# A change to a kernel

A Trainium2 kernel in Tile for eight cores. Each change is traced through the code before it is run; then its result is given, and at the end why.

## The inputs

From the reference program:

~~~python
D_MODEL = 1024
BATCH = 1
SEQ = 1024
DEPTH = 2
N_MIXERS = 2
FOX_HEADS = 16
FOX_HEAD_DIM = D_MODEL // FOX_HEADS
Q_BLOCK = 128
SSM_D_INNER = 2 * D_MODEL
SSM_HEAD_DIM = 64
SSM_HEADS = SSM_D_INNER // SSM_HEAD_DIM
SSM_GROUPS = 8
SSM_HEADS_PER_GROUP = SSM_HEADS // SSM_GROUPS
SSM_STATE = 128
SSM_CONV = 4
SSM_CHUNK = 128
SSM_CONV_DIM = SSM_D_INNER + 2 * SSM_GROUPS * SSM_STATE
SSM_IN_DIM = SSM_D_INNER + SSM_CONV_DIM + SSM_HEADS
D_FF = 4 * D_MODEL
LN_EPS = 1e-5
RMS_EPS = 1e-5
kernel_name = 'hybrid_fox_ssd_sqrelu_deepnorm_adaln'
_drawn_inputs = setup_float32
def setup_float32(seed: int = 0) -> dict:
    key = jax.random.key(0)
    ks = jax.random.split(key, 24)
    n_a = (DEPTH + 1) // 2
    n_b = DEPTH // 2
    beta = (8.0 * DEPTH) ** -0.25
    f32 = jnp.float32
    def nrm(k, shape, fan_in, s=1.0):
        return jax.random.normal(k, shape, f32) * (s * fan_in ** -0.5)
    def small(k, shape, s=0.02):
        return jax.random.normal(k, shape, f32) * s
    dt0 = jnp.exp(jax.random.uniform(ks[17], (n_b, SSM_HEADS), f32, np.log(1e-3), np.log(1e-1)))
    dt_bias = dt0 + jnp.log(-jnp.expm1(-dt0))
    a_log = jnp.log(jax.random.uniform(ks[18], (n_b, SSM_HEADS), f32, 1.0, 16.0))
    return {
        'x': jax.random.normal(ks[0], (BATCH, SEQ, D_MODEL), f32),
        'c': jax.random.normal(ks[1], (BATCH, D_MODEL), f32),
        'ada_w': nrm(ks[2], (DEPTH, D_MODEL, 6 * D_MODEL), D_MODEL, 0.1),
        'ada_b': small(ks[3], (DEPTH, 6 * D_MODEL), 0.01),
        'ln_mix_g': 1.0 + small(ks[4], (DEPTH, D_MODEL)),
        'ln_mix_b': small(ks[5], (DEPTH, D_MODEL)),
        'ln_mlp_g': 1.0 + small(ks[6], (DEPTH, D_MODEL)),
        'ln_mlp_b': small(ks[7], (DEPTH, D_MODEL)),
        'mlp_w1': nrm(ks[8], (DEPTH, D_MODEL, D_FF), D_MODEL),
        'mlp_w2': nrm(ks[9], (DEPTH, D_FF, D_MODEL), D_FF, beta),
        'fox_w_in': nrm(ks[10], (n_a, D_MODEL, 3 * D_MODEL + FOX_HEADS), D_MODEL),
        'fox_b_f': 2.0 + small(ks[11], (n_a, FOX_HEADS), 0.1),
        'fox_w_o': nrm(ks[12], (n_a, D_MODEL, D_MODEL), D_MODEL, beta),
        'ssm_w_in': nrm(ks[13], (n_b, D_MODEL, SSM_IN_DIM), D_MODEL),
        'ssm_conv_w': nrm(ks[14], (n_b, SSM_CONV, SSM_CONV_DIM), SSM_CONV),
        'ssm_conv_b': small(ks[15], (n_b, SSM_CONV_DIM)),
        'ssm_dt_bias': dt_bias,
        'ssm_a_log': a_log,
        'ssm_d': 1.0 + small(ks[16], (n_b, SSM_HEADS)),
        'ssm_norm_w': 1.0 + small(ks[19], (n_b, SSM_D_INNER)),
        'ssm_w_out': nrm(ks[20], (n_b, SSM_D_INNER, D_MODEL), SSM_D_INNER, beta),
    }
def setup_float32(seed=0):
    import zlib
    import numpy as np
    out = dict(_drawn_inputs(seed))
    spreads = {}
    factors = {'ada_b': 3.74, 'fox_b_f': 5.192, 'ssm_conv_b': 5.975, 'ssm_d': 8.0, 'ssm_norm_w': 8.0}
    for name, (base, spread) in spreads.items():
        noise = np.random.default_rng([zlib.crc32(name.encode()), seed]).standard_normal(out[name].shape)
        drawn = base * np.exp(spread * noise) if base else spread * noise
        out[name] = __import__('jax').numpy.asarray(drawn.astype(out[name].dtype))
    for name, factor in factors.items():
        out[name] = (out[name] * factor).astype(out[name].dtype)
    return out
def setup_inputs():
    return {k: jnp.asarray(v).astype(jnp.bfloat16) for k, v in setup_float32(0).items()}
~~~

## The kernel

This version passes the check below. Parts that the changes do not touch are left out, as marked.

~~~python
from concourse.libnrt import PhysicalAddress, get_dma_mask_from_physical, logical_to_physical_core_id
from concourse import mybir
import concourse.bass as bass
F32 = mybir.dt.float32
BF = mybir.dt.bfloat16
A = mybir.AluOpType
ACT = mybir.ActivationFunctionType
X = mybir.AxisListType.X
NEG = -1.0e30
ALPHA = float(4.0 ** 0.25)
EPS = 1e-5
LOOK = 17
DEPTH = 3
WARM = 8
def input_shard_spec():
    return {}
def kernel(tc, ins, outs):
    nc = tc.nc
    G = [list(range(8))]
    nosync = mybir.DependencyInfo(mybir.DependencyClass.NoSync, mybir.DependencyReason.SCHED_ONLY)
    dep = mybir.DependencyInfo(mybir.DependencyClass.Sync, mybir.DependencyReason.DATA)
    pid_sp = nc.sync.partition_id()
    pid_v = nc.vector.partition_id()
    def bc(ap, shape):
        return ap.to_broadcast(shape)
    specs = []
    def colspecs(src, ncols, width=256):
        r = src.rearrange("(k p) n -> p k n", p=128)
        kk = r.shape[1]
        for c in range(0, ncols, width):
            for k0 in range(0, kk, 8):
                specs.append((r[:, k0:k0 + 8, c:c + width], 8, width))
    idx = {}
    def mark(name):
        idx[name] = len(specs)
    wsrc = ins["ssm_w_in"][0]
    mark("wo"); colspecs(ins["fox_w_o"][0], 1024)
    mark("w1_0"); colspecs(ins["mlp_w1"][0], 4096)
    mark("w2_0"); colspecs(ins["mlp_w2"][0], 1024)
    order = [8, 9, 10, 11, 0, 1, 2, 3, 4, 5, 6, 7, 12, 13, 14, 15]
    mark("wz"); colspecs(wsrc[:, 0:1024], 1024)
    mark("wx")
    for o in order:
        colspecs(wsrc[:, 2048 + o * 256:2304 + o * 256], 256)
    mark("wz2"); colspecs(wsrc[:, 1024:2048], 1024)
    mark("wout")
    for kc in range(2):
        colspecs(ins["ssm_w_out"][0][kc * 1024:(kc + 1) * 1024, :], 1024)
    mark("w1_1"); colspecs(ins["mlp_w1"][1], 4096)
    mark("w2_1"); colspecs(ins["mlp_w2"][1], 1024)
    from contextlib import ExitStack
    es = ExitStack()
    ET = mybir.EngineType
    with es:
        wpool = es.enter_context(tc.sbuf_pool(name="wring", bufs=19))
        cst = es.enter_context(tc.sbuf_pool(name="cst", bufs=1))
        lnp = es.enter_context(tc.sbuf_pool(name="lnp", bufs=1))
        hpool = es.enter_context(tc.sbuf_pool(name="hp", bufs=1))
        pp = es.enter_context(tc.psum_pool(name="ps", bufs=4))
        pp2 = es.enter_context(tc.psum_pool(name="ps2", bufs=2))
        def psA(dt=F32):
            return pp.tile([128, 512 if dt == F32 else 1024], dt, name="psA", tag="psA")
        def psB():
            return pp2.tile([128, 1024], F32, name="psB", tag="psB")
        wt = []
        winst = []
        def wchunk(i):
            while len(wt) < min(len(specs), i + LOOK):
                src, kk, wd = specs[len(wt)]
                t = wpool.tile([128, kk, wd], BF, name="w", tag="w")
                ins_ = nc.sync.dma_start(out=t[:], in_=src)
                if len(winst) >= DEPTH:
                    tc.add_manual_dep(ins_.ins, winst[-DEPTH].ins.name, dep, reason="pace")
                winst.append(ins_)
                wt.append(t)
            return wt[i]
        l0 = ExitStack()
        p0 = l0.enter_context(tc.sbuf_pool(name="l0", bufs=1))
        def load(out, in_, big=False):
            i_ = nc.sync.dma_start(out=out, in_=in_)
            if big:
                if len(winst) >= 2:
                    tc.add_manual_dep(i_.ins, winst[-2].ins.name, dep, reason="pace")
                winst.append(i_)
        c8 = cst.tile([8, 128], BF, name="c8")
        load(c8[:], ins["c"][0].rearrange("(k p) -> k p", p=128))
        aw1 = wpool.tile([128, 8, 256], BF, name="w", tag="w")
        load(aw1[:], ins["ada_w"][0].rearrange("(k p) n -> p k n", p=128)[:, :, bass.ds(pid_sp * 256, 256)], True)
        rowB = cst.tile([96, 128], BF, name="rowB")
        load(rowB[:], ins["ada_b"][:, :].rearrange("l (k p) -> (l k) p", p=128))
        fw = ins["fox_w_in"][0].rearrange("(k p) n -> p k n", p=128)
        xs_ = []
        def load_x(r):
            t = wpool.tile([128, 2, 1024], BF, name="w", tag="w")
            load(t[:], ins["x"][0][r * 256:(r + 1) * 256, :].rearrange("(j p) d -> p j d", p=128), True)
            xs_.extend([t[:, 0, :], t[:, 1, :]])
        wqk = wpool.tile([128, 8, 2, 128], BF, name="w", tag="w")
        wv = p0.tile([128, 8, 130], BF, name="wv")
# ... lines 99 to 101 left out
        bfb = cst.tile([128, 2], BF, name="bfb")
        load(bfb[:], ins["fox_b_f"][:, bass.ds(pid_sp * 2, 2)].to_broadcast([128, 2]))
        load_x(1)
        load_x(2)
# ... lines 106 to 109 left out
        rowL = cst.tile([64, 128], BF, name="rowL")
        for i, n in enumerate(["ln_mix_g", "ln_mix_b", "ln_mlp_g", "ln_mlp_b"]):
            load(rowL[i * 16:(i + 1) * 16, :], ins[n][:, :].rearrange("l (k p) -> (l k) p", p=128))
        for i in range(5):
            t = wpool.tile([128, 8, 256], BF, name="w", tag="w")
            l, base = (0, pid_sp * 512 + 2048 + i * 256) if i < 2 else (1, pid_sp * 768 + (i - 2) * 256)
            load(t[:], ins["ada_w"][l].rearrange("(k p) n -> p k n", p=128)[:, :, bass.ds(base, 256)], True)
            aw2.append(t)
        rowC = cst.tile([128, 128], BF, name="rowC")
        load(rowC[:], ins["ssm_conv_w"][0].rearrange("t (k p) -> (t k) p", p=128))
        normb = cst.tile([128, 2048], BF, name="normb")
        load(normb[:], ins["ssm_norm_w"][:, :].to_broadcast([128, 2048]))
        rowCb = cst.tile([32, 128], BF, name="rowCb")
        load(rowCb[:], ins["ssm_conv_b"][0].rearrange("(k p) -> k p", p=128))
        cbrow = cst.tile([1, 2048], BF, name="cbrow")
        load(cbrow[:], ins["ssm_conv_b"][:, 0:2048])
        dtbrow = cst.tile([1, 32], BF, name="dtbrow")
        load(dtbrow[:], ins["ssm_dt_bias"][:, :])
        alogb = cst.tile([128, 32], BF, name="alogb")
        load(alogb[:], ins["ssm_a_log"][:, :].to_broadcast([128, 32]))
        dskb = cst.tile([128, 32], BF, name="dskb")
        load(dskb[:], ins["ssm_d"][:, :].to_broadcast([128, 32]))
        wdt = cst.tile([128, 8, 32], BF, name="wdt")
        load(wdt[:], wsrc.rearrange("(k p) n -> p k n", p=128)[:, :, 6144:6176])
        es.enter_context(tc.manual_schedule(engines={ET.PE, ET.DVE, ET.Activation}))
        ident = cst.tile([128, 128], BF, name="ident")
        nc.vector.memset(ident[:], 1.0)
        nc.gpsimd.affine_select(out=ident[:], in_=ident[:], compare_op=A.is_equal, fill=0.0, base=0, pattern=[[-1, 128]], channel_multiplier=1)
        triu = cst.tile([128, 128], F32, name="triu")
        nc.vector.memset(triu[:], 1.0)
        nc.gpsimd.affine_select(out=triu[:], in_=triu[:], compare_op=A.is_ge, fill=0.0, base=0, pattern=[[1, 128]], channel_multiplier=-1)
        negqk = cst.tile([128, 128], BF, name="negqk")
        nc.vector.memset(negqk[:], 0.0)
        nc.gpsimd.affine_select(out=negqk[:], in_=negqk[:], compare_op=A.is_ge, fill=NEG, base=0, pattern=[[-1, 128]], channel_multiplier=1)
        negkq = cst.tile([128, 128], BF, name="negkq")
        nc.vector.memset(negkq[:], 0.0)
        nc.gpsimd.affine_select(out=negkq[:], in_=negkq[:], compare_op=A.is_ge, fill=NEG, base=0, pattern=[[1, 128]], channel_multiplier=-1)
        strict = cst.tile([128, 128], BF, name="strict")
        nc.vector.memset(strict[:], 1.0)
        nc.gpsimd.affine_select(out=strict[:], in_=strict[:], compare_op=A.is_gt, fill=0.0, base=0, pattern=[[-1, 128]], channel_multiplier=1)
        onesf = cst.tile([128, 128], F32, name="onesf")
        nc.vector.memset(onesf[:], 1.0)
        onesb = cst.tile([128, 128], BF, name="onesb")
        nc.vector.memset(onesb[:], 1.0)
        onesd = cst.tile([128, 128], BF, name="onesd")
        nc.vector.memset(onesd[:], 1.0 / 1024.0)
        dum = cst.tile([128, 1], F32, name="dum")
        nc.vector.memset(dum[:], 1.0)
        nc.scalar.activation(dum[:], dum[:], ACT.Silu)
        trim1 = cst.tile([128, 128], F32, name="trim1")
        nc.gpsimd.tensor_scalar(out=trim1[:], in0=triu[:], scalar1=-1.0, scalar2=None, op0=A.add)
        triub = cst.tile([128, 128], BF, name="triub")
        nc.vector.tensor_copy(triub[:], triu[:])
        seg0 = cst.tile([128, 2, 8], F32, name="seg0")
        nc.vector.memset(seg0[:], 1.0)
        nc.vector.memset(seg0[:, :, 0:1], 0.0)
        epst = cst.tile([128, 1], F32, name="epst")
# ... lines 167 to 169 left out
        cond = cst.tile([128, 8], BF, name="cond")
# ... lines 171 to 180 left out
        m1 = cst.tile([128, 2], F32, name="m1")
        nc.vector.tensor_copy(m1[:], m1ps[:, 0:2])
        modT = cst.tile([128, 96], F32, name="modT")
        nc.vector.tensor_copy(modT[:], bT[:, 0:96])
        m1g = cst.tile([128, 8, 2], F32, name="m1g")
# ... lines 186 to 188 left out
        xT = p0.tile([128, 8, 1024], BF, name="xT")
        def xtr(r):
            tp = psA(BF)
            for k in range(8):
                nc.tensor.transpose(tp[:, k * 128:(k + 1) * 128], xs_[r][:, k * 128:(k + 1) * 128], ident[:])
            src = tp[:].rearrange("p (k t) -> p k t", k=8)
            if r % 2 == 0:
                nc.vector.tensor_copy(xT[:, :, r * 128:(r + 1) * 128], src)
            else:
                nc.scalar.copy(xT[:, :, r * 128:(r + 1) * 128], src)
        for i in range(10):
# ... lines 200 to 202 left out
        mod1 = cst.tile([128, 16], F32, name="mod1")
        nc.vector.tensor_tensor(out=mod1[:], in0=m1g[:].rearrange("p r j -> p (r j)"), in1=modT[:, 0:16], op=A.add)
        sc1 = cst.tile([128, 8], F32, name="sc1")
        nc.vector.tensor_scalar(out=sc1[:], in0=mod1[:, 8:16], scalar1=1.0, scalar2=None, op0=A.add)
        shb = cst.tile([128, 8], BF, name="shb")
        nc.vector.tensor_copy(shb[:], mod1[:, 0:8])
        wqks = p0.tile([128, 8, 2, 128], BF, name="wqks")
        wvs = p0.tile([128, 8, 130], BF, name="wvs")
        for k in range(8):
            if k < 5:
                nc.vector.tensor_scalar(out=wvs[:, k, :], in0=wv[:, k, :], scalar1=sc1[:, k:k + 1], scalar2=None, op0=A.mult)
            else:
                nc.scalar.activation(wvs[:, k, :], wv[:, k, :], ACT.Copy, scale=sc1[:, k:k + 1])
        vbps = psA()
        for k in range(8):
            nc.tensor.matmul(vbps[:, 0:130], bc(shb[:, k:k + 1], [128, 128]), wv[:, k, :], start=(k == 0), stop=(k == 7))
        vb = p0.tile([128, 130], F32, name="vb")
        nc.vector.tensor_copy(vb[:], vbps[:, 0:130])
        nc.vector.tensor_tensor(out=vb[:, 128:130], in0=vb[:, 128:130], in1=bfb[:], op=A.add)
        va = p0.tile([128, 8, 2, 65], BF, name="va")
        nc.gpsimd.memset(va[:], 1.0)
        ff = p0.tile([128, 2, 8], F32, name="ff")
        kst = p0.tile([128, 16, 64], BF, name="kst")
        qst = p0.tile([128, 16, 64], BF, name="qst")
# ... lines 227 to 229 left out
        qa = p0.tile([128, 2, 1024], BF, name="qa")
        ka = p0.tile([128, 2, 1024], BF, name="ka")
        nc.gpsimd.memset(qa[64:96, :, :], 1.0)
        nc.gpsimd.memset(qa[96:128, :, :], 0.0)
        def vproj(r0, n):
            ps = psA()
            for r in range(n):
                for k in range(8):
                    nc.tensor.matmul(ps[:, r * 130:(r + 1) * 130], xT[:, k, (r0 + r) * 128:(r0 + r + 1) * 128], wvs[:, k, :], start=(r == 0 and k == 0), stop=(r == n - 1 and k == 7))
            pv = ps[:, 0:n * 130].rearrange("p (r c) -> p r c", c=130)
            nc.vector.tensor_tensor(out=ff[:, :, r0:r0 + n].rearrange("p h r -> p r h"), in0=pv[:, :, 128:130], in1=bc(vb[:, 128:130].unsqueeze(1), [128, n, 2]), op=A.add)
            for h in range(2):
                nc.vector.tensor_tensor(out=va[:, r0:r0 + n, h, 0:64], in0=pv[:, :, h * 64:(h + 1) * 64],
                                        in1=bc(vb[:, h * 64:(h + 1) * 64].unsqueeze(1), [128, n, 64]), op=A.add)
        xtr(2)
        xtr(3)
# ... lines 246 to 256 left out
        bqk = p0.tile([128, 2], F32, name="bqk")
        nc.vector.tensor_copy(bqk[:], bps[:, 0:2])
        for j in range(2):
            for k in range(8):
                eng = nc.gpsimd if k >= 5 else nc.vector
                eng.tensor_scalar(out=wqks[:, k, j, :], in0=wqk[:, k, j, :], scalar1=sc1[:, k:k + 1], scalar2=None, op0=A.mult)
        vproj(6, 2)
        def qkproj(hf, j):
# ... lines 265 to 268 left out
            for h in range(2):
                hs = slice(h * 64, (h + 1) * 64)
                if j == 0:
                    nc.vector.tensor_scalar(out=qa[0:64, h, sl], in0=ps[hs, :], scalar1=bqk[hs, 0:1], scalar2=0.125, op0=A.add, op1=A.mult)
                elif hf == 1 and h == 1:
                    nc.vector.tensor_scalar(out=ka[0:64, h, sl], in0=ps[hs, :], scalar1=bqk[hs, 1:2], scalar2=None, op0=A.add)
                else:
                    nc.scalar.activation(ka[0:64, h, sl], ps[hs, :], ACT.Identity, bias=bqk[hs, 1:2])
        lf = p0.tile([128, 16], F32, name="lf")
# ... lines 278 to 280 left out
        inc = p0.tile([128, 16], F32, name="inc")
        nc.vector.tensor_tensor_scan(out=inc[:], data0=seg0[:].rearrange("p h b -> p (h b)"), data1=lf[:], initial=0.0, op0=A.mult, op1=A.add)
        qkproj(0, 1)
        cps = psA()
        nc.tensor.matmul(cps[:, 0:16], trim1[:], lf[:], start=True, stop=False)
        nc.tensor.matmul(cps[:, 0:16], onesf[:], inc[:], start=False, stop=True)
        ncum = p0.tile([128, 16], F32, name="ncum")
# ... lines 288 to 293 left out
        for h in range(2):
# ... lines 295 to 297 left out
            if h == 0:
                nc.vector.tensor_copy(ka[64:128, h, :], rp[0:64, :])
            else:
                nc.scalar.copy(ka[64:128, h, :], rp[0:64, :])
        pid_g = nc.gpsimd.partition_id()
        xres = lnp.tile([128, 8, 128], F32, name="xres", tag="xres")
        nc.gpsimd.tensor_scalar(out=xres[:], in0=xT[:, :, bass.ds(pid_g * 128, 128)], scalar1=ALPHA, scalar2=None, op0=A.mult)
        sendo = p0.tile([128, 8, 128], BF, name="sendo")
        recvo = p0.tile([128, 8, 128], BF, name="recvo")
        PTs = {}
        def p1t(qb, h):
            w = (qb + 1) * 128
            ps = psA() if qb == 3 else psB()
            lh = qa[:, h, qb * 128:(qb + 1) * 128]
            for c0 in range(0, w, 512):
                c1 = min(c0 + 512, w)
                last = c1 == w
                nc.tensor.matmul(ps[:, c0:c1], lh, ka[:, h, c0:c1], start=True, stop=not last)
                if last:
                    nc.tensor.matmul(ps[:, w - 128:w], ident[:], negqk[:], start=False, stop=True)
            nc.vector.tensor_reduce(out=qst[:, qb * 2 + h, 32:33], in_=ps[:, 0:w], axis=X, op=A.max, negate=True)
        def maxrow(Q):
            rp = psA(BF)
            for h in range(2):
                for i in range(2):
                    j = h * 2 + i
                    nc.tensor.transpose(rp[0:64, j * 128:(j + 1) * 128], qst[:, (2 * Q + i) * 2 + h, :], ident[:])
            nc.scalar.copy(qa[64:128, :, Q * 256:(Q + 1) * 256], rp[0:64, 0:512].rearrange("p (h t) -> p h t", h=2))
        def p2t(Q, kb):
            if kb == 0:
                PTs[Q] = p0.tile([128, 8, 2, 256], BF, name="PT", tag="PT", bufs=2)
            PT = PTs[Q]
            o0 = 128 if kb == 2 * Q + 1 else 0
            dg = kb >= 2 * Q
            ps = psA()
            for h in range(2):
                nc.tensor.matmul(ps[:, h * 256 + o0:(h + 1) * 256], ka[:, h, kb * 128:(kb + 1) * 128], qa[:, h, Q * 256 + o0:(Q + 1) * 256], start=(h == 0), stop=(h == 1 and not dg))
                if dg:
                    nc.tensor.matmul(ps[:, h * 256 + o0:h * 256 + o0 + 128], ident[:], negkq[:], start=False, stop=(h == 1))
            nc.scalar.activation(PT[:, kb, :, o0:256], ps[:].rearrange("p (h t) -> p h t", h=2)[:, :, o0:256], ACT.Exp)
        def pav(Q):
            PT = PTs[Q]
# ... lines 340 to 346 left out
            rc = p0.tile([128, 4, 1], F32, name="rc", tag="rc", bufs=2)
            nc.vector.reciprocal(rc[:], pov[:, :, 64:65])
            orow = p0.tile([128, 4, 64], BF, name="orow", tag="orow", bufs=2)
# ... lines 350 to 352 left out
        def ptr(Q):
            orow = orows[Q]
            tp = psA(BF)
            for i in range(2):
                nc.tensor.transpose(tp[:, i * 128:(i + 1) * 128], orow[:, i * 2:i * 2 + 2, :].rearrange("p h d -> p (h d)"), ident[:])
            nc.vector.tensor_copy(sendo[:, 2 * Q:2 * Q + 2, :].rearrange("p s t -> p (s t)"), tp[:, 0:256])
        mod = cst.tile([128, 96], F32, name="mod")
        def modpart(j0, n, c0, name):
            ps = psA()
            for j in range(n):
                for k in range(8):
                    nc.tensor.matmul(ps[:, j:j + 1], aw2[(j0 + j) // 2][:, k, ((j0 + j) % 2) * 128:((j0 + j) % 2 + 1) * 128], cond[:, k:k + 1], start=(k == 0), stop=(k == 7))
            m2 = cst.tile([128, n], F32, name="m2" + name)
            nc.vector.tensor_copy(m2[:], ps[:, 0:n])
            m2g = cst.tile([128, 8, n], F32, name="m2g" + name)
            with tc.collective(replica_groups=G, shared_outs=[m2g[:]], sems=1) as cc:
                cc.remote_dma_broadcast_einops(m2g[:], m2[:], remote_sem=cc.sems[0], repeat="R p f -> S p R f")
                cc.wait_inc(cc.sems[0], 16, acquire=[m2g[:]])
            nc.gpsimd.tensor_tensor(out=mod[:, c0:c0 + 8 * n].rearrange("p (r j) -> p r j", r=8), in0=m2g[:], in1=modT[:, c0:c0 + 8 * n].rearrange("p (r j) -> p r j", r=8), op=A.add)
        gate = {}
        gateb = cst.tile([128, 8], BF, name="gateb")
        lnc = {}
        def lnconst(l, wi):
            gcol = 48 * l + (16 if wi == 0 else 40)
            g1 = cst.tile([128, 8], F32, name=f"gate{l}{wi}")
            nc.gpsimd.tensor_scalar(out=g1[:], in0=mod[:, gcol:gcol + 8], scalar1=1.0, scalar2=None, op0=A.add)
            gate[l, wi] = g1
            gg = lnT[:, wi * 32 + l * 8: wi * 32 + l * 8 + 8]
            bb = lnT[:, wi * 32 + 16 + l * 8: wi * 32 + 16 + l * 8 + 8]
            if (l, wi) == (1, 1):
                nc.gpsimd.tensor_copy(gateb[:], g1[:])
                return
            shc, scc = (48 * l + 24, 48 * l + 32) if wi == 0 else (48, 56)
            At = cst.tile([128, 8], F32, name=f"A{l}{wi}")
            Bt = cst.tile([128, 8], F32, name=f"B{l}{wi}")
            ga = cst.tile([128, 8], F32, name=f"ga{l}{wi}")
            ba = cst.tile([128, 8], F32, name=f"ba{l}{wi}")
            nc.gpsimd.tensor_scalar(out=Bt[:], in0=mod[:, scc:scc + 8], scalar1=1.0, scalar2=None, op0=A.add)
            nc.gpsimd.tensor_tensor(out=At[:], in0=Bt[:], in1=gg, op=A.mult)
            nc.gpsimd.tensor_tensor(out=Bt[:], in0=Bt[:], in1=bb, op=A.mult)
            nc.gpsimd.tensor_tensor(out=Bt[:], in0=Bt[:], in1=mod[:, shc:shc + 8], op=A.add)
            nc.gpsimd.tensor_scalar(out=ga[:], in0=gg, scalar1=ALPHA, scalar2=None, op0=A.mult)
            nc.gpsimd.tensor_scalar(out=ba[:], in0=bb, scalar1=ALPHA, scalar2=None, op0=A.mult)
            lnc[l, wi] = (At, Bt, ga, ba)
        def seq(text):
            for w in text.split():
                if w[0] == "a":
                    p1t(int(w[1]), int(w[2]))
                elif w[0] == "b":
                    p2t(int(w[1]), int(w[2]))
                elif w[0] == "t":
                    ptr(int(w[1]))
                elif w[0] == "m":
                    maxrow(int(w[1]))
                else:
                    pav(int(w[1]))
        seq("a20 a21 a30 a31")
# ... lines 410 to 413 left out
        lnT = cst.tile([128, 64], F32, name="lnT")
# ... lines 415 to 418 left out
        aex = cst.tile([128, 32], F32, name="aex")
# ... lines 420 to 423 left out
        def stat(rs, st, b):
            nc.tensor.matmul(st[:, 0:256], onesd[:], rs[:, b].rearrange("p j t -> p (j t)"), start=(b == 0), stop=(b == 7))
        def proj_res(name, kk, rhs_of, g, xr):
            rs = lnp.tile([128, 8, 2, 128], BF, name="rs", tag="rs")
            st = psB()
            per = kk // 8
            for cg in range(4):
                for bb in range(2):
                    b = cg * 2 + bb
                    ps = psA()
                    for kc in range(per):
                        w = wchunk(idx[name] + cg * per + kc)
                        for k in range(8):
                            nc.tensor.matmul(ps[:, 0:128], w[:, k, bb * 128:(bb + 1) * 128], rhs_of(kc * 8 + k),
                                             start=(kc == 0 and k == 0), stop=(kc == per - 1 and k == 7))
                    nc.vector.scalar_tensor_tensor(out=rs[:, b, 0, :], in0=ps[:, 0:128], scalar=g[:, b:b + 1], in1=xr[:, b, :], op0=A.mult, op1=A.add)
                    nc.scalar.activation(rs[:, b, 1, :], rs[:, b, 0, :], ACT.Square)
                    if b == 3:
# ... lines 442 to 446 left out
        def warm(rs):
            ps = psA()
            for i in range(WARM):
                nc.tensor.matmul(ps[:], ident[:], rs[:, 0:2].rearrange("p b j t -> p (b j t)"), start=True, stop=True)
        def norm(rs, st, c, out, off=0, hsend=None):
            warm(rs)
            msq = lnp.tile([128, 128], F32, name="msq")
            mean = lnp.tile([128, 1, 128], F32, name="mean")
            rstd = lnp.tile([128, 1, 128], F32, name="rstd")
# ... lines 456 to 459 left out
            xh = lnp.tile([128, 8, 128], BF, name="xh", tag="xh")
            if hsend is not None:
                t3 = lnp.tile([128, 8, 3], F32, name="t3")
                nc.vector.tensor_tensor(out=t3[:], in0=rs[:, :, 0, 125:128], in1=bc(mean[:, :, 125:128], [128, 8, 3]), op=A.subtract)
            t = lnp.tile([128, 2, 128], F32, name="lnt", tag="lnt", bufs=2)
            nc.vector.tensor_tensor(out=t[:], in0=rs[:, 0:2, 0, :], in1=bc(mean[:], [128, 2, 128]), op=A.subtract)
            if hsend is not None:
                nc.vector.tensor_tensor(out=t3[:], in0=t3[:], in1=bc(rstd[:, :, 125:128], [128, 8, 3]), op=A.mult)
                nc.vector.tensor_tensor(out=t3[:], in0=t3[:], in1=bc(c[0][:].unsqueeze(2), [128, 8, 3]), op=A.mult)
                nc.vector.tensor_tensor(out=hsend[:].rearrange("p (k t) -> p k t", k=8), in0=t3[:], in1=bc(c[1][:].unsqueeze(2), [128, 8, 3]), op=A.add)
            def aff(b, dve):
                if dve:
                    nc.vector.tensor_scalar(out=out[:, b, off:off + 128], in0=xh[:, b, :], scalar1=c[0][:, b:b + 1], scalar2=c[1][:, b:b + 1], op0=A.mult, op1=A.add)
                else:
                    nc.scalar.activation(out[:, b, off:off + 128], xh[:, b, :], ACT.Identity, scale=c[0][:, b:b + 1], bias=c[1][:, b:b + 1])
            nc.vector.tensor_tensor(out=xh[:, 0:2], in0=t[:], in1=bc(rstd[:], [128, 2, 128]), op=A.mult)
            aff(0, True)
            aff(1, False)
            for a in (2, 4, 6):
                t = lnp.tile([128, 2, 128], F32, name="lnt", tag="lnt", bufs=2)
# ... lines 480 to 484 left out
        def resid(xh, c):
            xr = lnp.tile([128, 8, 128], F32, name="xres", tag="xres")
            for b in range(8):
                nc.gpsimd.tensor_scalar(out=xr[:, b, :], in0=xh[:, b, :], scalar1=c[2][:, b:b + 1], scalar2=c[3][:, b:b + 1], op0=A.mult, op1=A.add)
            return xr
        def mlp(l, uT, hook=None):
            hT = hpool.tile([128, 32, 128], BF, name="hT", tag="hT")
            w1 = idx[f"w1_{l}"]
            def act(f4, ps):
                hr = hpool.tile([128, 512], BF, name="hr", tag="hr", bufs=2)
                nc.scalar.activation(hr[:], ps[:], ACT.Relu)
                nc.vector.tensor_tensor(out=hT[:, f4 * 4:(f4 + 1) * 4, :].rearrange("p f t -> p (f t)"), in0=hr[:], in1=hr[:], op=A.mult)
# ... lines 497 to 521 left out
        cw = cst.tile([128, 160], F32, name="cw")
        nc.vector.tensor_copy(cw[:], cwp[:, 0:160])
        uT = lnp.tile([128, 8, 128], BF, name="uT")
# ... lines 525 to 527 left out
        l1 = ExitStack()
        p1 = l1.enter_context(tc.sbuf_pool(name="l1", bufs=1))
        diag = p1.tile([128, 4, 24, 128], BF, name="diag")
        for b0 in range(0, 24, 4):
            for t in range(4):
                o = t * 32 + (b0 if b0 < 16 else 8 + b0)
                nc.gpsimd.tensor_tensor(out=diag[:, t, b0:b0 + 4, :], in0=bc(ident[:].unsqueeze(1), [128, 4, 128]),
                                        in1=bc(cw[:, o:o + 4].unsqueeze(2), [128, 4, 128]), op=A.mult)
        hT = mlp(0, uT)
        rs, st = proj_res("w2_0", 32, lambda k: hT[:, k, :], gate[0, 1], xres)
        uS = p1.tile([128, 8, 131], BF, name="uS")
        halo = p1.tile([128, 9, 24], BF, name="halo")
        hsend = p1.tile([128, 24], BF, name="hsend")
# ... lines 541 to 545 left out
        zs = p1.tile([128, 2048], BF, name="zs")
# ... lines 547 to 555 left out
        dt = p1.tile([128, 32, 1], F32, name="dt")
        nc.scalar.activation(dt[:, :, 0], dps[:, 0:32], ACT.Softplus)
        nc.scalar.activation(dum[:], dt[:, 0, :], ACT.Exp, scale=-1.0)
        dA = p1.tile([128, 32], F32, name="dA")
        nc.vector.scalar_tensor_tensor(out=dA[:], in0=dt[:, :, 0], scalar=-1.0, in1=aex[:], op0=A.mult, op1=A.mult)
        dAs = p1.tile([128, 2, 32], BF, name="dAs")
        nc.vector.tensor_copy(dAs[:, 0], dA[:])
        nc.vector.tensor_tensor(out=dAs[:, 1], in0=dA[:], in1=dAs[:, 0], op=A.subtract)
        def zproj(c):
            ps = psA()
            for cc2 in range(2):
                w = wchunk(idx["wz2"] + (c % 2) * 2 + cc2)
                for k in range(8):
                    nc.tensor.matmul(ps[:, cc2 * 256:(cc2 + 1) * 256], uS[:, k, 3:131], w[:, k, :], start=(k == 0 and cc2 == 0), stop=(k == 7 and cc2 == 1))
            return ps[:]
        def zact(c, ps):
            nc.scalar.activation(zs[:, c * 512:(c + 1) * 512], ps, ACT.Silu)
# ... lines 573 to 575 left out
        cst_ = p1.tile([128, 64], F32, name="cst_")
        Ee = p1.tile([128, 32, 1], F32, name="Ee")
        dtot = p1.tile([128, 32], F32, name="dtot")
        wst = p1.tile([128, 32, 1], F32, name="wst")
        LT = hpool.tile([128, 32, 128], BF, name="hT", tag="hT")
        MMt = {}
        for j, tags in ((0, ("ta", "td")), (1, ("tb", "te"))):
            for i in range(2):
                MMt[j, i] = p1.tile([128, 4, 4, 128], BF, name="MM", tag=tags[i])
        MMs = {}
        def mm(g):
            for j, eng in ((0, nc.vector), (1, nc.gpsimd)):
                MM = MMt[j, g // 4][:, g % 4]
                eng.tensor_tensor(out=MM, in0=bc(triub[:].unsqueeze(1), [128, 4, 128]), in1=bc(dAs[:, j, g * 4:g * 4 + 4].unsqueeze(2), [128, 4, 128]), op=A.mult)
                MMs[g, j] = MM
        def lt(g):
            ps = psA()
            for j in range(2):
                nc.tensor.matmul(ps[:], strict[:], MMs[g, j].rearrange("p h l -> p (h l)"), start=(j == 0), stop=False)
            nc.tensor.matmul(ps[:].rearrange("p (h l) -> p h l", h=4), ident[:], bc(negkq[:].unsqueeze(1), [128, 4, 128]), start=False, stop=True)
            nc.scalar.activation(LT[:, g * 4:g * 4 + 4, :].rearrange("p h l -> p (h l)"), ps[:], ACT.Exp)
        def xproj(blocks):
            ps = psA()
            n = len(blocks)
            for i, b in enumerate(blocks):
                w = wchunk(idx["wx"] + order.index(b // 2))
                for k in range(8):
                    nc.tensor.matmul(ps[:, i * 131:(i + 1) * 131], w[:, k, (b % 2) * 128:(b % 2 + 1) * 128], uS[:, k, :], start=(k == 0 and i == 0), stop=(k == 7 and i == n - 1))
            return ps
        Br = p1.tile([128, 1024], BF, name="Br")
        BT = p1.tile([128, 8, 128], BF, name="BT")
        sendS = p1.tile([128, 8, 264], BF, name="sendS", tag="tc")
        recvS = p1.tile([128, 8, 264], BF, name="recvS", tag="tr")
        def states(c):
            ps = psA()
            for gg in range(2):
                g = c * 2 + gg
                nc.tensor.matmul(ps[:, gg * 256:(gg + 1) * 256], Br[:, g * 128:(g + 1) * 128], xw[:, g * 256:(g + 1) * 256], start=(gg == 0), stop=(gg == 1))
            nc.scalar.copy(sendS[:, c * 2:c * 2 + 2, 0:256], ps[:].rearrange("p (g d) -> p g d", g=2))
# ... lines 615 to 618 left out
        def proj(b0, n):
            ps = xproj(list(range(b0, b0 + n)))
            for i in range(n):
                src[b0 + i] = ps[:, i * 131:(i + 1) * 131]
        def projE(b0, n, dve):
            ps = xproj(list(range(b0, b0 + n)))
            for h in sorted({b // 8 for b in range(b0, b0 + n)}):
                if h not in xb:
                    xb[h] = p1.tile([128, 8, 131], BF, name="xb", tag="xb", bufs=2)
                lo, hi = max(b0, h * 8), min(b0 + n, h * 8 + 8)
                (nc.vector.tensor_copy if dve else nc.scalar.copy)(xb[h][:, lo - h * 8:hi - h * 8, :].rearrange("p b t -> p (b t)"), ps[:, (lo - b0) * 131:(hi - b0) * 131])
        def taps(grp):
            acc = p1.tile([128, 4, 128], F32, name="acc", tag="acc", bufs=2)
            bl = [grp * 4 + i for i in range(4)]
            for i, b in enumerate(bl):
                nc.scalar.activation(acc[:, i, :], src[b][:, 0:128], ACT.Identity, scale=cw[:, b:b + 1], bias=cw[:, 128 + b:129 + b])
            for i0 in (0, 2):
                for t in range(1, 4):
                    for i in (i0, i0 + 1):
                        b = bl[i]
                        nc.vector.scalar_tensor_tensor(out=acc[:, i, :], in0=src[b][:, t:t + 128], scalar=cw[:, t * 32 + b:t * 32 + b + 1], in1=acc[:, i, :], op0=A.mult, op1=A.add)
            accs[grp] = acc
        def silu(grp):
            cv = BT[:, grp * 4 - 16:grp * 4 - 12, :]
            nc.scalar.activation(cv, accs[grp][:], ACT.Silu)
            cvs[grp] = cv
        def weigh(c, x_):
            nc.vector.tensor_tensor(out=xw[:, c * 512:(c + 1) * 512].rearrange("p (h d) -> p h d", h=8), in0=x_.rearrange("p (h d) -> p h d", h=8),
                                    in1=bc(wst[:, c * 8:(c + 1) * 8, :], [128, 8, 64]), op=A.mult)
        def rows(grp):
            cv = cvs[grp]
            tp = psA(BF)
            for i in range(4):
                nc.tensor.transpose(tp[:, i * 128:(i + 1) * 128], cv[:, i, :], ident[:])
            nc.scalar.copy(Br[:, (grp - 4) * 512:(grp - 3) * 512], tp[:, 0:512])
        def crows(grp):
            ps = psA()
            for i in range(4):
                b = grp * 4 + i
                for t in range(4):
                    nc.tensor.matmul(ps[:, i * 128:(i + 1) * 128], xb[b // 8][:, b % 8, t:t + 128], diag[:, t, b, :], start=(t == 0 and i == 0), stop=False)
            nc.tensor.matmul(ps[:], onesb[0:1, :], cbrow[0:1, grp * 512:grp * 512 + 512], start=False, stop=True)
            nc.scalar.activation(xs[:, grp * 512:(grp + 1) * 512], ps[:], ACT.Silu)
            weigh(grp, xs[:, grp * 512:(grp + 1) * 512])
            hs = slice(grp * 8, grp * 8 + 8)
            xsv = xs[:].rearrange("p (h d) -> p h d", h=32)
            nc.gpsimd.tensor_tensor(out=xdt[:, hs], in0=xsv[:, hs], in1=bc(dt[:, hs, :], [128, 8, 64]), op=A.mult)
            nc.gpsimd.tensor_tensor(out=xD[:, hs], in0=xsv[:, hs], in1=bc(dskb[:, hs].unsqueeze(2), [128, 8, 64]), op=A.mult)
        mm(0)
        nc.vector.tensor_copy(cst_[:], cs[:, 0:64])
        nc.vector.tensor_tensor(out=wst[:, :, 0], in0=cst_[:, 32:64], in1=cst_[:, 0:32], op=A.subtract)
        nc.scalar.activation(Ee[:, :, 0], cst_[:, 0:32], ACT.Exp)
        nc.scalar.activation(dtot[:], cst_[:, 32:64], ACT.Exp)
        nc.scalar.activation(wst[:, :, 0], wst[:, :, 0], ACT.Exp)
        nc.vector.tensor_copy(uS[:, :, 0:3], halo[:, bass.ds(pid_v, 1), :].rearrange("p o (k t) -> p (o k) t", k=8))
        for g in range(1, 5):
            mm(g)
        nc.vector.tensor_tensor(out=wst[:, :, 0], in0=wst[:, :, 0], in1=dt[:, :, 0], op=A.mult)
        proj(16, 3)
        proj(19, 3)
        taps(4)
        lt(0)
        lt(1)
        for g in range(5, 8):
            mm(g)
        nc.vector.tensor_copy(sendS[:, :, 256:260], dtot[:].rearrange("p (s h) -> p s h", s=8))
        nc.vector.tensor_tensor(out=sendS[:, :, 260:264], in0=dtot[:].rearrange("p (s h) -> p s h", s=8), in1=sendS[:, :, 256:260], op=A.subtract)
        lt(2)
        proj(22, 2)
        lt(3)
        taps(5)
        projE(0, 3, False)
        lt(4)
        lt(5)
        projE(3, 3, False)
        lt(6)
        lt(7)
        zact(0, zp[:, 0:512])
        zact(1, zp[:, 512:1024])
        silu(4)
        projE(6, 3, False)
        projE(9, 3, True)
        xs = p1.tile([128, 2048], BF, name="xs", tag="tb")
        xw = p1.tile([128, 2048], BF, name="xw", tag="ta")
        xdt = p1.tile([128, 32, 64], BF, name="xdt", tag="td")
        xD = p1.tile([128, 32, 64], BF, name="xD")
        rows(4)
        crows(0)
        silu(5)
        rows(5)
        crows(1)
        states(0)
        projE(12, 3, True)
        states(1)
        projE(15, 1, True)
        crows(2)
        xres = resid(xh, lnc[0, 1])
        crows(3)
        projE(24, 3, False)
        states(2)
        states(3)
        with tc.collective(replica_groups=G, shared_outs=[recvS[:]], sems=1) as cc:
            cc.remote_dma_broadcast_einops(recvS[:], sendS[:], remote_sem=cc.sems[0], rearrange="R p S f -> S p R f")
            cc.wait_inc(cc.sems[0], 16, acquire=[recvS[:]])
        sendP = p1.tile([128, 8, 256], BF, name="sendP", tag="tc")
        recvP = p1.tile([128, 8, 256], BF, name="recvP")
        nc.gpsimd.memset(sendP[:, 0, :], 0.0)
        Hs = {}
        dec = p1.tile([128, 8, 4], F32, name="dec")
        nc.vector.tensor_tensor(out=dec[:], in0=recvS[:, :, 256:260], in1=recvS[:, :, 260:264], op=A.add)
        nc.gpsimd.tensor_copy(sendP[:, 1, :], recvS[:, 0, 0:256])
        for c in range(2, 8):
            Hs[c] = p1.tile([128, 256], F32, name="H", tag="H", bufs=3)
            for h in range(4):
                hd = slice(h * 64, h * 64 + 64)
                prev = recvS[:, 0, hd] if c == 2 else Hs[c - 1][:, hd]
                scan_i = nc.vector.scalar_tensor_tensor(out=Hs[c][:, hd], in0=prev, scalar=dec[:, c - 1, h:h + 1], in1=recvS[:, c - 1, hd], op0=A.mult, op1=A.add)
            cast_i = nc.gpsimd.tensor_copy(sendP[:, c, :], Hs[c][:])
        with tc.collective(replica_groups=G, shared_outs=[recvP[:]], sems=1) as cc:
            cc.remote_dma_broadcast_einops(recvP[:], sendP[:], remote_sem=cc.sems[0], rearrange="R p S f -> S p R f")
            cc.wait_inc(cc.sems[0], 16, acquire=[recvP[:]])
        CT = p1.tile([128, 8, 128], BF, name="CT")
        CB = p1.tile([128, 8, 128], BF, name="CB")
        projE(27, 3, False)
        projE(30, 2, False)
        for c in range(2):
            ps = psA()
            for i in range(4):
                b = c * 4 + i
                for t in range(4):
                    nc.tensor.matmul(ps[:, i * 128:(i + 1) * 128], diag[:, t, 16 + b, :], xb[3][:, b, t:t + 128], start=(t == 0 and i == 0), stop=(t == 3 and i == 3))
            for i in range(4):
                b = c * 4 + i
                nc.scalar.activation(CT[:, b, :], ps[:, i * 128:(i + 1) * 128], ACT.Silu, bias=cw[:, 152 + b:153 + b])
        zz = zproj(2)
        zact(2, zz)
        for c in range(2):
            ps = psA()
            for i in range(4):
                g = c * 4 + i
                nc.tensor.matmul(ps[:, i * 128:(i + 1) * 128], BT[:, g, :], CT[:, g, :], start=(i == 0), stop=(i == 3))
            nc.scalar.copy(CB[:, c * 4:(c + 1) * 4, :].rearrange("p g l -> p (g l)"), ps[:])
        zz = zproj(3)
        zact(3, zz)
        nc.scalar.activation(dum[:], dt[:, 0, :], ACT.Abs_reciprocal_sqrt, bias=epst[:])
        EZ = p1.tile([128, 32, 64], BF, name="EZ", tag="te")
        YZ = p1.tile([128, 2048], BF, name="YZ", tag="tr")
        zsv = zs[:].rearrange("p (h d) -> p h d", h=32)
        for c in range(4):
            hs = slice(c * 8, c * 8 + 8)
            i_ = nc.gpsimd.tensor_tensor(out=EZ[:, hs], in0=zsv[:, hs], in1=bc(Ee[:, hs, :], [128, 8, 64]), op=A.mult)
            if c >= 2:
                tc.add_manual_dep(i_.ins, cast_i.ins.name, nosync, reason="order")
        for c in range(4):
            for g in (2 * c, 2 * c + 1):
                eng = nc.vector if c != 3 else nc.gpsimd
                i_ = eng.tensor_tensor(out=LT[:, g * 4:(g + 1) * 4, :], in0=LT[:, g * 4:(g + 1) * 4, :], in1=bc(CB[:, g:g + 1, :], [128, 4, 128]), op=A.mult)
                if c == 3:
                    tc.add_manual_dep(i_.ins, cast_i.ins.name, nosync, reason="order")
        for c in range(4):
            ps = psA()
            nc.tensor.matmul(ps[:], ident[:], xD[:, c * 8:(c + 1) * 8, :].rearrange("p h d -> p (h d)"), start=True, stop=False)
            for i in range(8):
                h = c * 8 + i
                nc.tensor.matmul(ps[:, i * 64:(i + 1) * 64], LT[:, h, :], xdt[:, h, :], start=False, stop=(i == 7))
            nc.vector.tensor_tensor(out=YZ[:, c * 512:(c + 1) * 512], in0=ps[:], in1=zs[:, c * 512:(c + 1) * 512], op=A.mult)
        ss = p1.tile([128, 8], F32, name="ss")
        rr = p1.tile([128, 8], F32, name="rr")
        yg = p1.tile([128, 2048], BF, name="yg", tag="tb")
        sqd = p1.tile([128, 256], BF, name="sqd")
        ynT = p1.tile([128, 16, 128], BF, name="ynT", tag="td")
        accs = [psB(), psB()]
        rs = lnp.tile([128, 8, 2, 128], BF, name="rs", tag="rs")
        yos = []
        def yoff(c):
            ps = psA()
            for gg in range(2):
                g = c * 2 + gg
                nc.tensor.matmul(ps[:, gg * 256:(gg + 1) * 256], CT[:, g, :], recvP[:, g, :], start=(gg == 0), stop=(gg == 1))
            yos.append(ps)
        tps = {}
        def gate1(c):
            cl = slice(c * 512, (c + 1) * 512)
            yo = p1.tile([128, 512], BF, name="yo", tag="yo", bufs=2)
            nc.vector.tensor_tensor(out=yo[:], in0=yos[c][:], in1=EZ[:, c * 8:(c + 1) * 8].rearrange("p h d -> p (h d)"), op=A.mult)
            nc.vector.tensor_tensor(out=yg[:, cl], in0=yo[:], in1=YZ[:, cl], op=A.add)
            for gg in range(2):
                g = c * 2 + gg
                nc.scalar.activation(sqd[:], yg[:, g * 256:(g + 1) * 256], ACT.Square, accum_out=ss[:, g:g + 1])
            nc.scalar.activation(rr[:, 2 * c:2 * c + 2], ss[:, 2 * c:2 * c + 2], ACT.Abs_reciprocal_sqrt, scale=1.0 / 256.0, bias=epst[:])
        def gate2(c):
            tp = psA(BF)
            for gg in range(2):
                g = c * 2 + gg
                yn = p1.tile([128, 256], BF, name="yn", tag="yn", bufs=3)
                nc.vector.scalar_tensor_tensor(out=yn[:], in0=yg[:, g * 256:(g + 1) * 256], scalar=rr[:, g:g + 1], in1=normb[:, g * 256:(g + 1) * 256], op0=A.mult, op1=A.mult)
                for i in range(2):
                    j = gg * 2 + i
                    nc.tensor.transpose(tp[:, j * 128:(j + 1) * 128], yn[:, i * 128:(i + 1) * 128], ident[:])
            tps[c] = tp
        def gate3(c):
            nc.scalar.copy(ynT[:, c * 4:(c + 1) * 4, :].rearrange("p k t -> p (k t)"), tps[c][:, 0:512])
        yoff(0)
        yoff(1)
        yoff(2)
        gate1(0)
        gate1(1)
        gate2(0)
        gate3(0)
        gate1(2)
        for c in range(4):
            if c < 3:
                gate2(c + 1)
                gate3(c + 1)
            if c == 0:
                yoff(3)
                gate1(3)
            if c == 3:
                st = psA()
            for b in range(8):
                acc = accs[b // 4][:, (b % 4) // 2 * 512 + (b % 2) * 128:(b % 4) // 2 * 512 + (b % 2 + 1) * 128]
                w = wchunk(idx["wout"] + (c // 2) * 4 + b // 2)
                for kk in range(4):
                    nc.tensor.matmul(acc, w[:, (c % 2) * 4 + kk, (b % 2) * 128:(b % 2 + 1) * 128], ynT[:, c * 4 + kk, :],
                                     start=(c == 0 and kk == 0 and b % 2 == 0), stop=(c == 3 and kk == 3 and b % 2 == 1))
                if c == 3 and b % 2 == 1:
                    for b_ in (b - 1, b):
                        acc = accs[b_ // 4][:, (b_ % 4) // 2 * 512 + (b_ % 2) * 128:(b_ % 4) // 2 * 512 + (b_ % 2 + 1) * 128]
                        nc.vector.scalar_tensor_tensor(out=rs[:, b_, 0, :], in0=acc, scalar=gate[1, 0][:, b_:b_ + 1], in1=xres[:, b_, :], op0=A.mult, op1=A.add)
                        nc.scalar.activation(rs[:, b_, 1, :], rs[:, b_, 0, :], ACT.Square)
                if c == 3 and b >= 4 and b % 2 == 1:
                    stat(rs, st, b - 5)
                    stat(rs, st, b - 4)
        for b in range(4, 8):
            stat(rs, st, b)
        uT = lnp.tile([128, 8, 128], BF, name="uT")
        gps = psB()
        for b in range(8):
            nc.tensor.matmul(gps[:, b * 128:(b + 1) * 128], bc(gateb[:, b:b + 1], [128, 128]), ident[:], start=(b % 4 == 0), stop=(b % 4 == 3))
        xh = norm(rs, st, lnc[1, 0], uT)
        l1.close()
        p1 = es.enter_context(tc.sbuf_pool(name="l2", bufs=1))
        xrb = p1.tile([128, 8, 128], BF, name="xrb")
        for b in range(8):
            nc.gpsimd.tensor_scalar(out=xrb[:, b, :], in0=xh[:, b, :], scalar1=lnc[1, 0][2][:, b:b + 1], scalar2=lnc[1, 0][3][:, b:b + 1], op0=A.mult, op1=A.add)
        grow = p1.tile([128, 1024], F32, name="grow")
        xrr = p1.tile([128, 1024], BF, name="xrr")
        lng = p1.tile([128, 1024], BF, name="lng")
        lnb = p1.tile([128, 1024], BF, name="lnb")
        fin = p1.tile([128, 8, 1024], BF, name="fin")
        nc.gpsimd.memset(fin[:], 0.0)
        def hook():
            tp = psA(BF)
            for b in range(8):
                nc.tensor.transpose(tp[:, b * 128:(b + 1) * 128], xrb[:, b, :], ident[:])
            nc.vector.tensor_copy(xrr[:], tp[:])
            for i in range(2):
                nc.scalar.copy(grow[:, i * 512:(i + 1) * 512], gps[:, i * 512:(i + 1) * 512])
            nc.scalar.dma_start(out=lng[:], in_=ins["ln_mlp_g"][1:2, :].to_broadcast([128, 1024]))
            nc.scalar.dma_start(out=lnb[:], in_=ins["ln_mlp_b"][1:2, :].to_broadcast([128, 1024]))
        hT = mlp(1, uT, hook)
        r1 = p1.tile([128, 1024], F32, name="r1")
        rg = p1.tile([128, 1024], F32, name="rg")
        bst = p1.tile([128, 5, 6], F32, name="bst")
        mv = p1.tile([128, 2], F32, name="mv")
        rstd = p1.tile([128, 1], F32, name="rstd1")
        nmr = p1.tile([128, 1], F32, name="nmr")
        grps = [(0, 256), (256, 256), (512, 256), (768, 128), (896, 128)]
        for gi, (c0, wd) in enumerate(grps):
# ... lines 888 to 893 left out
            nc.vector.tensor_tensor(out=rg[:, cl], in0=ps[:, 0:wd], in1=grow[:, cl], op=A.mult)
            nc.vector.tensor_tensor(out=r1[:, cl], in0=rg[:, cl], in1=xrr[:, cl], op=A.add)
            nc.vector.bn_stats(bst[:, gi, :], r1[:, cl])
        nc.vector.bn_aggr(mv[:], bst[:].rearrange("p c s -> p (c s)"))
        nc.scalar.activation(rstd[:], mv[:, 1:2], ACT.Abs_reciprocal_sqrt, bias=epst[:])
        xrow = p1.tile([128, 1024], BF, name="xrow")
        xn = p1.tile([128, 512], BF, name="xn")
        pa_, pb_, pc_ = slice(0, 256), slice(256, 512), slice(512, 1024)
        nc.vector.scalar_tensor_tensor(out=rg[:, pa_], in0=r1[:, pa_], scalar=mv[:, 0:1], in1=lng[:, pa_], op0=A.subtract, op1=A.mult)
        nc.vector.scalar_tensor_tensor(out=xrow[:, pa_], in0=rg[:, pa_], scalar=rstd[:], in1=lnb[:, pa_], op0=A.mult, op1=A.add)
        nc.vector.scalar_tensor_tensor(out=nmr[:], in0=mv[:, 0:1], scalar=-1.0, in1=rstd[:], op0=A.mult, op1=A.mult)
        nc.scalar.activation(xn[:], r1[:, pc_], ACT.Identity, scale=rstd[:], bias=nmr[:])
        nc.vector.scalar_tensor_tensor(out=rg[:, pb_], in0=r1[:, pb_], scalar=mv[:, 0:1], in1=lng[:, pb_], op0=A.subtract, op1=A.mult)
        nc.vector.scalar_tensor_tensor(out=xrow[:, pb_], in0=rg[:, pb_], scalar=rstd[:], in1=lnb[:, pb_], op0=A.mult, op1=A.add)
        nc.vector.tensor_tensor(out=xn[:], in0=xn[:], in1=lng[:, pc_], op=A.mult)
        nc.vector.tensor_tensor(out=xrow[:, pc_], in0=xn[:], in1=lnb[:, pc_], op=A.add)
        parts = [slice(i * 256, (i + 1) * 256) for i in range(4)]
        with tc.collective(replica_groups=G, shared_outs=[fin[:]], sems=4) as cc:
            for arm in tc.SwitchCoreId([ET.Pool], n=128):
# ... lines 913 to 915 left out
                if me == 0:
                    cc.wait_entry_barrier(synchronizes=[fin[:]])
                    for h, hs in enumerate(parts):
                        nc.gpsimd.tensor_copy(fin[:, 0, hs], xrow[:, hs])
                        cc.wait_inc(cc.sems[h], sum(m.bit_count() for m in masks[1:]), acquire=[fin[:, :, hs]])
                else:
                    pa = PhysicalAddress.from_phys(phys[0], node_id=arm.node_id_4)
                    for h, hs in enumerate(parts):
                        cc.remote_dma(fin[:, me, hs], xrow[:, hs], remote_sem=cc.sems[h], pid=pa.pnc, routing_id=pa.rid, dma_engine_mask=masks[me])
        o = outs[0][0].rearrange("(r p) f -> p r f", p=128)
        for h, hs in enumerate(parts):
            (nc.sync if h % 2 == 0 else nc.scalar).dma_start(out=o[:, :, hs], in_=fin[:, :, hs])
~~~

## The check

Each version is built for the chip and then run in the instruction-level simulator with its race detector on. The run must end, and the outputs must be finite and agree with the reference within bounds. A version can fail by a data race, a semaphore race, a deadlock, NaN or inf, wrong values, a read of memory that it has not written, or a refusal by the build. The simulator fills memory that was never written with NaN and refuses most reads of bytes that still belong to an earlier tile. Tile gives a tile its slot at its first write; tiles of one tag take their slots in the order in which the code first writes them, while other ready work may be reordered; a deadlock over slots is found when the kernel is built. The race detector takes semaphore waits and drains, with what follows from them, as order. Queue order serves between TensorE's matmuls and transposes, except in the row-tile case below; on another engine it does not order a compute instruction's write after an earlier compute instruction's read, whatever the distance. It also counts as data races, when nothing orders them, two engines on one PSUM bank and 32-partition quadrant, reads included; two matmuls from different row tiles of one tiling mode into one bank and quadrant; and two Pool instructions in which different Q7 cores both read or both write the same 16 partitions, the cores being counted from each operand's start partition. A wait on an engine's compute instruction covers its earlier compute instructions. Most reads of SBUF or PSUM bytes last written under another tensor's name are refused, padding included.

## Change 1, to the kernel above

~~~diff
--- before.py
+++ after.py
@@ -732,7 +732,8 @@
             for h in range(4):
                 hd = slice(h * 64, h * 64 + 64)
                 prev = recvS[:, 0, hd] if c == 2 else Hs[c - 1][:, hd]
-                scan_i = nc.vector.scalar_tensor_tensor(out=Hs[c][:, hd], in0=prev, scalar=dec[:, c - 1, h:h + 1], in1=recvS[:, c - 1, hd], op0=A.mult, op1=A.add)
+                eng = nc.vector if h < 3 else nc.gpsimd
+                eng.scalar_tensor_tensor(out=Hs[c][:, hd], in0=prev, scalar=dec[:, c - 1, h:h + 1], in1=recvS[:, c - 1, hd], op0=A.mult, op1=A.add)
             cast_i = nc.gpsimd.tensor_copy(sendP[:, c, :], Hs[c][:])
         with tc.collective(replica_groups=G, shared_outs=[recvP[:]], sems=1) as cc:
             cc.remote_dma_broadcast_einops(recvP[:], sendP[:], remote_sem=cc.sems[0], rearrange="R p S f -> S p R f")
@@ -764,17 +765,20 @@
         EZ = p1.tile([128, 32, 64], BF, name="EZ", tag="te")
         YZ = p1.tile([128, 2048], BF, name="YZ", tag="tr")
         zsv = zs[:].rearrange("p (h d) -> p h d", h=32)
+        ez_ = []
         for c in range(4):
             hs = slice(c * 8, c * 8 + 8)
             i_ = nc.gpsimd.tensor_tensor(out=EZ[:, hs], in0=zsv[:, hs], in1=bc(Ee[:, hs, :], [128, 8, 64]), op=A.mult)
             if c >= 2:
-                tc.add_manual_dep(i_.ins, cast_i.ins.name, nosync, reason="order")
+                ez_.append(i_)
         for c in range(4):
             for g in (2 * c, 2 * c + 1):
                 eng = nc.vector if c != 3 else nc.gpsimd
                 i_ = eng.tensor_tensor(out=LT[:, g * 4:(g + 1) * 4, :], in0=LT[:, g * 4:(g + 1) * 4, :], in1=bc(CB[:, g:g + 1, :], [128, 4, 128]), op=A.mult)
                 if c == 3:
                     tc.add_manual_dep(i_.ins, cast_i.ins.name, nosync, reason="order")
+                    for e_ in ez_:
+                        tc.add_manual_dep(e_.ins, i_.ins.name, nosync, reason="order")
         for c in range(4):
             ps = psA()
             nc.tensor.matmul(ps[:], ident[:], xD[:, c * 8:(c + 1) * 8, :].rearrange("p h d -> p (h d)"), start=True, stop=False)
~~~

### Trace

1. Hunks, in order.
 - Scan loop: for `h == 3` the `scalar_tensor_tensor` goes to Pool; `h` 0 to 2 stay on VectorE. It touches `Hs[c]` (tag "H", three slots, [128, 256] fp32), `recvS`, `dec`. The name `scan_i` disappears.
 - EZ loop: the edge from EZ c = 2, 3 to `cast_i` is removed; the two instructions go into `ez_`.
 - LT loop: for c == 3 (g = 6, 7) each EZ in `ez_` gets a NoSync edge to the LT product. No shape, tag or PSUM bank changes.

2. Names. `scan_i` is assigned only in the old line and read in no printed line. `cast_i` is still bound on every trip. `ez_` holds two entries before its use. `eng` is rebound in each loop before use. Every printed reader has its name.

3. Is the Pool operation legal? Out is `Hs[c][:, 192:256]`, fp32 in SBUF. `prev` is bf16 `recvS[:, 0, 192:256]` at c = 2 and fp32 `Hs[c - 1][:, 192:256]` later; in1 is bf16 `recvS`, scalar a [128, 1] fp32 slice of `dec`. All lie in SBUF from partition 0, so the Trainium skill's PSUM ban for GpSimd is not met. The skill does not say whether this particular opcode is accepted on Pool; the kernel's other Pool arithmetic is `tensor_scalar` and `tensor_tensor`. This remains a residual risk of a build refusal, with no printed line that proves one.

4. Values by trip. c = 2: columns 192:256 = recvS[:, 0] * dec[:, 1, 3] + recvS[:, 1]. c = 4: from Hs[3] and dec[:, 3, 3]. c = 7: from Hs[6], dec[:, 6, 3] and recvS[:, 6]. The four heads still cover 0:256 before the cast. The formula and the fp32 carry are the same, so values stay.

5. Does the cast read columns not yet written? `cast_i = nc.gpsimd.tensor_copy(sendP[:, c, :], Hs[c][:])` reads all 256 columns: three VectorE writes, one Pool write. Tile records both producers and gives the waits. The Pool-to-Pool chain keeps each core on its own 16 partitions, since every operand starts at partition 0. The stale-byte hazard between different Q7 cores does not arise.

6. Slot reuse: can the Pool write of Hs[5] overtake a reader of Hs[2]? Slots run Hs[2], Hs[3], Hs[4], then Hs[5] takes the first. Readers of Hs[2] are VectorE and Pool at c = 3 and the cast at c = 2. The release depends on all accessors, so the slot is not handed over before the cast. On Pool, the write at c = 5 also reads the Pool result of c = 4 and needs that completion; a wait on it covers earlier Pool work. The question closes on the release.

7. `recvS` gains Pool readers up to c = 7. `YZ` takes its slot (tag "tr") at its first VectorE write, held back by the release of every `recvS` accessor, the Pool ones included. `dec` is written by VectorE before any Pool read and is bufs=1 under its own tag.

8. Direction of the new edges. In `tc.add_manual_dep(ins_.ins, winst[-DEPTH].ins.name, dep, ...)` the first argument follows the second. So EZ 2 and 3 now follow LT 6 and 7, which are traced later. Does this close a cycle? LT 6 and 7 need LT, `CB` and `cast_i`; `CB` for c = 1 comes from a ScalarE copy placed before `zact(3, zz)`. None reads EZ. EZ 2 and 3 need `zs` and `Ee`. Their first consumer is gate1(2), after all YZ products on the manually ordered VectorE queue. No path leads from EZ 2 or 3 back to LT 6 or 7.

9. Slot "te": EZ c = 0 has no new edge and remains its first write. The old order after `cast_i` survives through LT. Both ends are Pool instructions; the Pool engine is absent from the `manual_schedule` set, and scheduling happens on leaving the context, so a later-traced predecessor is an ordinary graph edge. gate1's reads of EZ get data waits as before.

10. Weighing: races, slots, values and cycles close. The riskiest new access is the Pool write into the shared H tile, closed by the release of Hs[2]. What remains is whether the build accepts the opcode on Pool, and the forward edge. The forecast is a pass, with a build refusal second.

Verdict before the run: it passes the check (chance of passing: 70 in 100).

### Result

The version was refused by the build.

~~~text
ValueError: I-2551: Engine Pool is invalid for TensorScalarPtr instruction. Must be DVE. A scalar_tensor_tensor runs only on the Vector engine (DVE), and the compiler refuses the program. Use nc.vector.scalar_tensor_tensor
~~~

## Trying a fix

Step 3 left this open as a risk. Error I-2551's `TensorScalarPtr` is the `scalar_tensor_tensor` that `eng` sends to Pool at `h == 3`, six trips, `c` 2 to 7. Pool needs accepted forms: `tensor_scalar`, then in-place `tensor_tensor`, as `lnconst` uses on `Bt`. Other printed `scalar_tensor_tensor` calls use `nc.vector`.

~~~diff
--- before.py
+++ after.py
@@ -733,6 +733,9 @@
                 hd = slice(h * 64, h * 64 + 64)
                 prev = recvS[:, 0, hd] if c == 2 else Hs[c - 1][:, hd]
-                eng = nc.vector if h < 3 else nc.gpsimd
-                eng.scalar_tensor_tensor(out=Hs[c][:, hd], in0=prev, scalar=dec[:, c - 1, h:h + 1], in1=recvS[:, c - 1, hd], op0=A.mult, op1=A.add)
+                if h < 3:
+                    nc.vector.scalar_tensor_tensor(out=Hs[c][:, hd], in0=prev, scalar=dec[:, c - 1, h:h + 1], in1=recvS[:, c - 1, hd], op0=A.mult, op1=A.add)
+                else:
+                    nc.gpsimd.tensor_scalar(out=Hs[c][:, hd], in0=prev, scalar1=dec[:, c - 1, h:h + 1], scalar2=None, op0=A.mult)
+                    nc.gpsimd.tensor_tensor(out=Hs[c][:, hd], in0=Hs[c][:, hd], in1=recvS[:, c - 1, hd], op=A.add)
             cast_i = nc.gpsimd.tensor_copy(sendP[:, c, :], Hs[c][:])
         with tc.collective(replica_groups=G, shared_outs=[recvP[:]], sems=1) as cc:
~~~

Both Pool forms already build in this kernel, and the fp32 product plus the received state gives the same recurrence. Twelve Pool instructions replace six; no tile or byte is added, and every operand starts at partition 0, so each core keeps its partitions. The refusal may have hidden a fault in the edges from `EZ` to the later-traced `LT` products. No cycle shows in the printed code, so a pass is likelier. Chance of passing: 77 in 100.

The patched version passed the check.

The run confirms that Pool takes the `h == 3` head as `tensor_scalar` and `tensor_tensor`, and that the outputs stay within bounds; the patched version was not run on a chip. The patch cures the fault and keeps the whole change. It gives up the single fused instruction per trip: Pool now writes those columns and reads them back. The reversed `EZ` edges passed with it, not in a run of their own.

## Why change 1 failed

A `scalar_tensor_tensor` is accepted on VectorE only, whatever its operands, shapes and slots. The rule comes from the build's message. The kernel before the change met it because the scan line named `nc.vector` for all four heads. On Pool the same arithmetic can be written, as the patch does, as a `tensor_scalar` followed by a `tensor_tensor`.

On a chip. The build refuses this version, so no program exists and nothing reaches a chip.

The trace in hindsight. Step 3 asked the right question, "whether this particular opcode is accepted on Pool", but answered it only for the operands: their dtypes, memory space and start partition. It then left the opcode as a "residual risk", and step 10 still forecast a pass with a refusal second. An operation whose operands are legal on an engine is not thereby legal there.

The printed code held a hint, not the rule. The other printed `scalar_tensor_tensor` calls are made on `nc.vector`, in `proj_res`, the `dA` line, `taps`, `gate2`, the residual add after the `wout` matmuls and the final normalisation. Step 3 itself noted that the kernel's other Pool arithmetic uses `tensor_scalar` and `tensor_tensor`. That pattern should have ranked the refusal first.

The refused build did not test steps 5 to 9 on waits, slots and the reversed NoSync edges. The patched version keeps the second hunk and the cast at c = 7 as they are, so its pass supports step 8's finding that the edges close no cycle. It also agrees with steps 5 to 7, though with two Pool instructions per trip in place of one.

To carry over. When a change moves an instruction to another engine, check that the engine accepts that opcode before checking waits and slots; here `scalar_tensor_tensor` is accepted on VectorE only, whatever its operands.
